# A change to a kernel

A Trainium2 kernel in raw Bass. Each change is traced through the code before it is run; then its result is given, and at the end why.

## The inputs

From the reference program:

~~~python
D_MODEL = 1024
BATCH = 1
SEQ = 256
DEPTH = 1
DEC_BATCH = 8
DEC_SEQ = 4
PAST_LEN = 2048
PAGE_SIZE = 128
D_RNN = D_MODEL
N_GATE_BLOCKS = 8
GATE_BLOCK = D_RNN // N_GATE_BLOCKS
CONV_A_WIDTH = 4
RG_C = 8.0
D_CONF = D_MODEL
CONF_WIDTH = 31
N_EXPERTS = 32
TOP_K = 4
D_EXPERT = D_MODEL
SWIGLU_LIMIT = 7.0
SWIGLU_ALPHA = 1.702
EPS = 1e-6
D_IN = D_RNN + 2 * D_CONF + 2 * D_MODEL
kernel_name = 'hawk_conformer_moe_parallel_step'
_drawn_inputs = setup_inputs
def setup_inputs(seed: int = 0) -> dict:
    key = jax.random.key(seed)
    ks = jax.random.split(key, 40)
    f32 = jnp.float32
    nrm = lambda k, shape, s: jax.random.normal(k, shape, f32) * s
    L = DEPTH
    lam_u = jax.random.uniform(ks[10], (L, D_RNN), f32, minval=0.9, maxval=0.999)
    lam_s = lam_u ** (1.0 / RG_C)
    return {
        'x_prompt': nrm(ks[0], (BATCH, SEQ, D_MODEL), 1.0),
        'x_sample': nrm(ks[1], (DEC_BATCH, DEC_SEQ, D_MODEL), 1.0),
        'state_conv_a': nrm(ks[2], (L, DEC_BATCH, CONV_A_WIDTH - 1, D_RNN), 1.0),
        'state_h': nrm(ks[3], (L, DEC_BATCH, D_RNN), 0.5),
        'state_conf': nrm(ks[4], (L, DEC_BATCH, CONF_WIDTH - 1, D_CONF), 0.5),
        'g_mix': 1.0 + nrm(ks[5], (L, D_MODEL), 0.02),
        'w_in': nrm(ks[6], (L, D_MODEL, D_IN), D_MODEL ** -0.5),
        'w_conv_a': nrm(ks[7], (L, CONV_A_WIDTH, D_RNN), CONV_A_WIDTH ** -0.5),
        'b_conv_a': nrm(ks[8], (L, D_RNN), 0.02),
        'w_rg_a': nrm(ks[9], (L, N_GATE_BLOCKS, GATE_BLOCK, GATE_BLOCK), GATE_BLOCK ** -0.5),
        'b_rg_a': nrm(ks[11], (L, D_RNN), 0.02),
        'w_rg_x': nrm(ks[12], (L, N_GATE_BLOCKS, GATE_BLOCK, GATE_BLOCK), GATE_BLOCK ** -0.5),
        'b_rg_x': nrm(ks[13], (L, D_RNN), 0.02),
        'rg_lambda': jnp.log(lam_s) - jnp.log1p(-lam_s),
        'w_conf_dw': nrm(ks[14], (L, CONF_WIDTH, D_CONF), CONF_WIDTH ** -0.5),
        'b_conf_dw': nrm(ks[15], (L, D_CONF), 0.02),
        'g_conf_ln': 1.0 + nrm(ks[16], (L, D_CONF), 0.02),
        'b_conf_ln': nrm(ks[17], (L, D_CONF), 0.02),
        'w_conf_pw': nrm(ks[18], (L, D_CONF, D_MODEL), D_CONF ** -0.5),
        'b_conf_pw': nrm(ks[19], (L, D_MODEL), 0.02),
        'w_out': nrm(ks[20], (L, D_MODEL, D_MODEL), D_MODEL ** -0.5),
        'g_ffn': 1.0 + nrm(ks[21], (L, D_MODEL), 0.02),
        'w_router': nrm(ks[22], (L, D_MODEL, N_EXPERTS), D_MODEL ** -0.5),
        'b_router': nrm(ks[23], (L, N_EXPERTS), 0.01),
        'w_gate': nrm(ks[24], (L, N_EXPERTS, D_MODEL, D_EXPERT), D_MODEL ** -0.5),
        'b_gate': nrm(ks[25], (L, N_EXPERTS, D_EXPERT), 0.02),
        'w_up': nrm(ks[26], (L, N_EXPERTS, D_MODEL, D_EXPERT), D_MODEL ** -0.5),
        'b_up': nrm(ks[27], (L, N_EXPERTS, D_EXPERT), 0.02),
        'w_down': nrm(ks[28], (L, N_EXPERTS, D_EXPERT, D_MODEL), D_EXPERT ** -0.5),
        'b_down': nrm(ks[29], (L, N_EXPERTS, D_MODEL), 0.02),
        'g_final': 1.0 + nrm(ks[30], (D_MODEL,), 0.02),
    }
def setup_inputs(seed=0):
    import zlib
    import numpy as np
    out = dict(_drawn_inputs(seed))
    spreads = {}
    factors = {'b_rg_a': 12.833,
     'b_conf_ln': 3.131,
     'b_router': 3.109,
     'b_gate': 6.605,
     'b_up': 8.0,
     'b_down': 6.285,
     'g_final': 21.28,
     'b_rg_x': 5.056}
    for name, (base, spread) in spreads.items():
        noise = np.random.default_rng([zlib.crc32(name.encode()), seed]).standard_normal(out[name].shape)
        drawn = base * np.exp(spread * noise) if base else spread * noise
        out[name] = __import__('jax').numpy.asarray(drawn.astype(out[name].dtype))
    for name, factor in factors.items():
        out[name] = (out[name] * factor).astype(out[name].dtype)
    return out
~~~

## The kernel

This version passes the check below. Parts that the changes do not touch are left out, as marked.

~~~python
from contextlib import ExitStack
import numpy as np
import concourse.bass as bass
from concourse import mybir
from concourse.alu_op_type import AluOpType as ALU
ACT = mybir.ActivationFunctionType
F32 = mybir.dt.float32
BF16 = mybir.dt.bfloat16
I32 = mybir.dt.int32
AX_X = mybir.AxisListType.X
P = 128
D = 1024
NT = D // P
T_P = 256
SEQS, STEPS = 8, 4
T_S = SEQS * STEPS
T = T_P + T_S
TILES = 3
T_PAD = TILES * P
KA, KC = 4, 31
HA, HC = KA - 1, KC - 1
E = 32
CAP = 64
EPS = 1e-6
RG_C = 8.0
LIMIT, ALPHA = 7.0, 1.702
W_DW, W_CA, B_CA, B_RA, B_RX, LAM, B_DW, G_LN, B_LN, B_PW = 0, 31, 35, 36, 37, 38, 39, 40, 41, 42
N_PAR = 43
SLOTS = 6
KQ = NT // 2
SLOT = 4096
MIX_CHUNKS = 14
EARLY = 8
AHEAD = 5
TILE_ORDER = (2, 0, 1)
BK_GU, BK_D, BK_X, BK_SEL, BK_HT, BK_OUT = 0, 2, 3, 4, 5, 6
BANKS = 7
OUT_BANKS = (BK_OUT, BK_GU, BK_SEL)
# ... lines 39 to 63 left out
JOBS = mixer_jobs()
JOB = {name: j for j, (name, _) in enumerate(JOBS)}
def emptied_before(j, who):
    return sum(w == who for _, w in JOBS[:j + 1])
def build(nc, A, O):
    with ExitStack() as ctx:
        def sb(name, shape, dt=F32):
            return ctx.enter_context(nc.sbuf_tensor(name, shape, dt))
        def sem(name):
            return ctx.enter_context(nc.semaphore(name))
        ring = sb("ring", [P, SLOTS, SLOT])
        acc = sb("acc", [P, TILES, D])
# ... lines 76 to 80 left out
        g_ffn = sb("g_ffn_c", [P, NT])
        ident = sb("ident", [P, P])
# ... lines 83 to 89 stand in the diff
        ones_h = sb("ones_h", [P, P], BF16)
        h0 = sb("h0", [P, NT, SEQS])
        stat = sb("stat", [P, 8 * TILES])
# ... lines 93 to 103 left out
        at = [0]
# ... lines 105 to 148 left out
        at[0] = 0
        h_tok = take(SLOT)[:, 0:TILES * D].rearrange("p (i d) -> p i d", i=TILES)
        h_cm_w = take(NT * T_PAD)
# ... lines 152 to 157 stand in the diff
        x_e_w = take(2 * NT * CAP)
        x_e = x_e_w.rearrange("p (k b s) -> p k b s", b=2, k=NT)
        hid_t_w = take(2 * NT * CAP)
        hid_t = hid_t_w.rearrange("p (b k q s) -> p b k q s", b=2, k=KQ, q=2)
        st_h = hid_t_w[:, 0:D]
        h_rest = hid_t_w[:, 0:D]
        y_e = take(D)
# ... lines 165 to 172 left out
        sel_w = sel_w_w.rearrange("p (i d s) -> p i d s", i=TILES, d=2)
        inv_b = sel_w_w[:, 0:3 * P // 2].bitcast(BF16).rearrange("p (s t) -> p s t", s=3)
        inv_r = sel_w_w[:, 3 * P // 2:3 * P // 2 + P]
        sel_t = take(T_PAD)
        lgr = sel_t[:, 0:TILES * (E + 4)].rearrange("p (i e) -> p i e", i=TILES)
        pick = take(2 * 2 * CAP // 2).bitcast(BF16).rearrange("p (b m s) -> p b m s", b=2, m=2)
# ... lines 179 to 184 left out
        ps = ctx.enter_context(nc.psum_tensor("ps", [P, 8, 512], F32))
# ... lines 186 to 197 left out
        s_part = sem("bias_parts_steps")
        s_btab = sem("bias_tables_ready")
        s_zrow = sem("spare_rows_cleared")
        s_gfin = sem("g_final_row_loaded")
        s_gps = sem("g_final_half_spread")
        s_gsb = sem("g_final_half_in_sbuf")
# ... lines 204 to 210 left out
        used = sem("chunks_used")
        filled = sem("psum_filled")
# ... lines 213 to 219 left out
        s_sq = sem("squares_summed")
        s_ms = sem("mean_squares_ready")
        s_root = sem("roots_ready")
# ... lines 223 to 252 left out
        s_low = sem("h_low_parts_ready")
# ... lines 254 to 267 left out
        s_pickd = sem("down_bias_picks_ready")
        s_xg = sem("piece_inputs_gathered")
        s_xe = sem("piece_inputs_in_sbuf")
        s_gc = sem("gate_clamped")
# ... lines 272 to 278 stand in the diff
        s_htp = sem("hidden_turned")
        s_hts = sem("hidden_t_in_sbuf")
        s_stp = sem("selection_turned")
        s_sts = sem("selection_t_in_sbuf")
# ... lines 283 to 291 stand in the diff
        s_fin = sem("final_rows_ready")
        s_end = sem("results_stored")
        def flat(ap):
            n = len(ap.shape)
            return ap if n == 2 else ap.rearrange({3: "a b c -> (a b) c", 4: "a b c d -> (a b c) d"}[n])
# ... lines 297 to 301 left out
        w_down = A["w_down"][0].rearrange("e (q p k) n -> e q p (k n)", q=2, k=KQ)
        HALF = SLOT // 2
        def cols(t):
            return slice(t // KQ * 512 + t % KQ, (t // KQ + 1) * 512, KQ)
        def slot_half(n, h):
            return ring[:, n % SLOTS, h * HALF:(h + 1) * HALF]
# ... lines 308 to 315 left out
        def d_chunk(e, q):
            past = type(e) is not int or e > AHEAD or (e, q) == (AHEAD, 1)
# ... lines 318 to 323 stand in the diff
            return 32 * (n // SLOTS + 1) - (16 if n % SLOTS == 0 else 0)
        def slot_of(m):
            return (MIX_CHUNKS + m) % SLOTS
# ... lines 327 to 342 left out
        def more_pieces(eng, most, piece, before=None, after=None):
            with eng.If(most > CAP):
                done = eng.alloc_register("pieces_done")
                eng.reg_mov(done, 0)
                with eng.Fori(1, -(-T // CAP)) as r:
                    if before is not None:
                        before(r)
                    with eng.Fori(0, E) as e:
                        count = eng.value_load(counts[0:1, bass.ds(e, 1)], min_val=0, max_val=T)
                        with eng.If(count > r * CAP):
                            piece(e, eng.snap(done), r)
                            eng.reg_add(done, done, 1)
                if after is not None:
                    after()
        with nc.Block() as block:
            @block.sync
            def _(sp):
# ... lines 360 to 453 left out
                most = longest(sp)
# ... lines 455 to 459 left out
                with sp.Fori(EARLY + 2, E) as e:
                    for q in range(4):
# ... lines 462 to 484 stand in the diff
                pool.memset(tri[:], 1.0).then_inc(s_seed, 1)
                pool.memset(ones[:], 1.0 / D).then_inc(s_const, 1)
# ... lines 487 to 496 left out
                pool.tensor_tensor(cntf[:, 0:E], ident[:, 0:E], ident[:, E:2 * E], ALU.add).then_inc(s_seed, 1)
                pool.wait_ge(s_seed, 3)
                pool.tensor_tensor(bias_rows[:], cntf[:, 0:E], ident[:, 2 * E:3 * E], ALU.add).then_inc(s_const, 1)
                pool.wait_ge(s_va[1], 16)
                for name, r, n in (("w_conf_dw", W_DW, KC), ("w_conv_a", W_CA, KA), ("b_conv_a", B_CA, 1),
                                   ("b_rg_a", B_RA, 1), ("b_rg_x", B_RX, 1), ("rg_lambda", LAM, 1), ("b_conf_dw", B_DW, 1),
# ... lines 503 to 509 stand in the diff
                                       A[("b_gate", "b_up", "b_down")[m]][0]).then_inc(s_bias[m], 16)
                def split_bias(m):
                    pool.wait_ge(s_bias[m], 48)
                    for s in range(3):
                        n = (3 - s) * E
                        ins = pool.tensor_copy(bias[0:n, m, :], raw_bias[m][0:n, :])
                        if s == 2:
# ... lines 517 to 527 stand in the diff
                        v = vx[:, cc, HC:HC + T_P]
# ... lines 529 to 549 left out
                        split_bias(c // 2 - 1)
# ... lines 551 to 556 stand in the diff
                pool.tensor_copy(new_cols[:, :, R_VS:R_XP].rearrange("p c (s t) -> p c s t", s=SEQS),
# ... lines 558 to 562 left out
                for c in range(1, NT):
# ... lines 564 to 567 left out
                    pool.tensor_tensor(v_sum, vc[:, 0, :] if c == 1 else v_sum, vc[:, c, :], ALU.add).then_inc(s_vsum, 1)
                for c in range(1, NT):
# ... lines 570 to 572 left out
                    pool.tensor_tensor(v_sq[0], v_sq[0], v_sq[c], ALU.add).then_inc(s_vsq, 1)
# ... lines 574 to 583 stand in the diff
                act.dma_start(g_mix[:], A["g_mix"][0].rearrange("(p k) -> p k", k=NT)).then_inc(s_gain, 16)
                act.dma_start(acc[0:T_S, 2, :], flat(A["x_sample"])).then_inc(s_x[2], 16)
                act.wait_ge(s_const, 1)
                act.activation(stat[:, 8 * TILES - 1:], ones[:, 0:1], ACT.Sqrt)
                def empty(name):
                    act.wait_ge(filled, JOB[name] + 1)
                    return bank(JOB[name])
                def square(i, dst, sums):
                    act.activation(dst, acc[:, i, :], ACT.Square, accum_out=stat[:, sums + i:sums + i + 1]).then_inc(s_sq, 1)
                def root(i, n, means):
                    act.wait_ge(s_ms, n)
                    act.activation(stat[:, means + 3 + i:means + 4 + i], stat[:, means + i:means + i + 1],
                                   ACT.Sqrt).then_inc(s_root, 1)
# ... lines 597 to 770 left out
                def expert(e, b, pair):
                    if b == 0:
                        selection(pair - 1)
                    turned(e - 1, 1 - b)
                    sigmoid(e)
                    if type(e) is not int or e < E - 1:
                        output(e - 1, 1 - b, d_chunk(e - 1, 1))
# ... lines 778 to 837 stand in the diff
                def fill(name):
                    j = JOB[name]
# ... lines 840 to 1069 left out
                def gather_pair(e, half):
                    if half == 0:
                        pe.wait_ge(s_sel, e)
                        if type(e) is int and e == 2:
                            pe.wait_ge(s_split, 2 * TILES)
                            pe.wait_ge(s_low, TILES)
                            pe.wait_ge(s_zrow, 1)
                    pe.wait_ge(s_xe, e + half)
                    gather_half(BK_X, half)
                def gate_up_bias(k, b, m, bk=BK_GU):
                    if m == 0:
                        pe.wait_ge(s_pick, k + 1)
# ... lines 1082 to 1089 stand in the diff
                        for h in range(2):
                            if h == 0 and t == KQ // 2 and halves:
# ... lines 1092 to 1095 left out
                def gate_up_chunk(b, q, slot, fill, bk=BK_GU, last=None, halves=False):
                    pe.wait_ge(landed[slot], fill)
                    gate_up_rows(b, q, ring[:, slot, :], q % 2 == 1 if last is None else last, bk, halves).then_inc(used, 1)
                def gate_up(k, b, slots, fills, spread=None, early_waits=None, paired=True):
                    gate_up_bias(k, b, 0)
                    pe.wait_ge(s_xe, k + (2 - b if paired else 1))
                    for q in range(4):
# ... lines 1103 to 1109 stand in the diff
                def turn_selection(k, g):
# ... lines 1111 to 1116 left out
                def hidden_ready(k):
                    pe.wait_ge(s_hid, k + 1)
                    if not (type(k) is int and k == 0):
                        pe.wait_ge(s_hts, k)
# ... lines 1121 to 1124 left out
                def down_bias(k, b, bk=BK_D):
                    pe.wait_ge(s_hts, k + 1)
                    pe.wait_ge(s_pickd, k + 1)
                    if not (type(k) is int and k == 0):
                        if bk == BK_D:
                            pe.wait_ge(s_y, k)
# ... lines 1131 to 1138 stand in the diff
                            ins = nc.tensor.matmul(ps[h * CAP:(h + 1) * CAP, bk, :], hid_t[:, b, k % KQ, k // KQ, :],
                                                   w[:, h * 512:(h + 1) * 512], start=False, stop=(k == NT - 1))
                    return ins
                def down_chunk(b, q, slot, fill, bk=BK_D):
                    pe.wait_ge(landed[slot], fill)
                    rows = [ring[:, slot, t * D:(t + 1) * D] for t in range(4)]
                    down_rows(b, 4 * q, rows, bk).then_inc(used, 1)
                def down(k, b, slots, fills, gathered=None):
                    for q in range(2):
# ... lines 1148 to 1154 left out
                        elif type(k) is int and (k, q) == (0, 1):
                            pe.wait_ge(s_fdr, 32)
                            pe.wait_ge(landed[slots[q]], fills[q])
                            here = [ring[:, slots[q], t * D:(t + 1) * D] for t in range(2)]
# ... lines 1159 to 1165 stand in the diff
                    if bk is None:
# ... lines 1167 to 1176 stand in the diff
                                                   y_e[:, c * 256:(c + 1) * 256], start=True, stop=True)
                    ins.then_inc(s_sc, 1)
# ... lines 1179 to 1202 left out
                slots, fills = slots_from(0, 7), fills_from(0, 7)
# ... lines 1204 to 1216 left out
                for q in range(2, 4):
                    gate_up_chunk(1, q, slots[3 + q], fills[3 + q], BK_OUT)
                hidden_ready(0)
# ... lines 1220 to 1232 stand in the diff
                            down_bias(EARLY, 1 - b)
                            pe.wait_ge(s_early, 96)
                            down_rows(1 - b, 0, early_down[0:4])
                            gather_pair(e + 1, 1)
                            down_rows(1 - b, 4, early_down[4:]).then_inc(s_dearly, 1)
                        else:
                            down(e - 1, 1 - b, *ring_place(d_chunk, e - 1, 2, since), gathered=e + 1 if b else None)
# ... lines 1240 to 1258 stand in the diff
                hidden_ready(E - 1)
                turn_selection(E - 1, E // 2 - 1)
# ... lines 1261 to 1299 stand in the diff
                pe.wait_ge(s_hts, E)
# ... lines 1301 to 1312 stand in the diff
                    gather(k, 0)
                    gate_up(k, 0, slots_from(N_CHUNKS, 4), fills_from(N_CHUNKS, 4, n), paired=False)
                    hidden_ready(k)
                    turn_selection(k, g)
# ... lines 1317 to 1324 stand in the diff
                def link(ins):
                    steps[0] += 1
                    ins.then_inc(ord_v, 1)
                    dve.wait_ge(ord_v, steps[0])
                def full(name):
                    dve.wait_ge(filled, JOB[name] + 1)
# ... lines 1331 to 1337 left out
                def mean_square(i, n, sums):
                    m = sums + 3 + i
                    dve.wait_ge(s_sq, n)
                    V.tensor_scalar(stat[:, m:m + 1], stat[:, m - 3:m - 2], 1.0 / D, EPS, ALU.mult, ALU.add).then_inc(s_ms, 1)
                def inverse(i, n, sums):
                    m = sums + 3 + i
                    dve.wait_ge(s_root, n if n <= TILES else n + 1)
                    link(V.reciprocal(stat[:, m + 6:m + 7], stat[:, m + 3:m + 4]))
                    return stat[:, m + 6:m + 7]
# ... lines 1347 to 1639 left out
                def hidden(k):
# ... lines 1641 to 1644 left out
                    V.scalar_tensor_tensor(hid, u_e, 1.0, g_e, ALU.add, ALU.mult).then_inc(s_prod, 1)
# ... lines 1646 to 1666 stand in the diff
# ... lines 1667 to 1698 left out
# ... lines 1699 to 1704 stand in the diff
                        add_tile(pair - 1, 0)
# ... lines 1706 to 1736 left out
                def last_add(i, c):
                    g = E // 2 - 1
                    if c == 0:
                        dve.wait_ge(s_sca, i + 1)
# ... lines 1741 to 1768 stand in the diff
                    take_inputs(k, 0)
                    clamp_gate(k, N_CHUNKS + 6 * n + 1)
# ... lines 1771 to 1791 stand in the diff
# ... lines 1792 to 1808 left out
~~~

## The check

Each version is built for the chip and then run in the instruction-level simulator with its race detector on. The run must end, and the outputs must be finite and agree with the reference within bounds. A version can fail by a data race, a semaphore race, a deadlock, NaN or inf, wrong values, a read of memory that it has not written, or a refusal by the build. The simulator fills memory that was never written with NaN and refuses most reads of bytes that still belong to an earlier tile.

## Change 1, to the kernel above

~~~diff
--- before.py
+++ after.py
@@ -83,7 +83,10 @@
         ones = sb("ones", [P, P])
         slot_no = sb("slot_no", [P, CAP])
         bias_rows = sb("bias_rows", [P, E], BF16)
-        bias = sb("bias", [P, 3, D], BF16)
+        bias_w = sb("bias", [P, 3 * D // 2])
+        bias = bias_w[:, :].bitcast(BF16).rearrange("p (m n) -> p m n", m=3)
+        BR = 3 * E
+        gain_row = bias_w[BR:BR + 1, 0:D]
         st_rows = sb("st_rows", [P, D])
         tri = sb("tri", [P, P], BF16)
         tri_s = sb("tri_s", [P, P], BF16)
@@ -152,6 +155,9 @@
         h_cm = h_cm_w.rearrange("p (i k t) -> p i k t", i=TILES, k=NT)
         spare = ws[:, 0:SLOT]
         g_fin = ws[:, SLOT:SLOT + D]
+        acc_s = acc[:, 2, 0:256]
+        g_fin_s = acc[:, 2, 256:512]
+        same_token = acc[:, 2, 512:512 + P]
         w_rg_w = w_rg[:].rearrange("p m c n -> p (m c n)")
         h_split = take(3 * 2 * D // 2).bitcast(BF16).rearrange("p (s i d) -> p s i d", s=3, i=2)
         h_rows = take(D // 2).bitcast(BF16)
@@ -272,7 +278,6 @@
         s_uc = sem("up_clamped")
         s_gu0 = sem("first_gate_up_complete")
         s_dearly = sem("early_down_complete")
-        s_last = sem("last_rows_landed")
         s_sig = sem("gate_sigmoid_ready")
         s_prod = sem("gate_up_product_ready")
         s_hid = sem("hidden_ready")
@@ -283,9 +288,15 @@
         s_y = sem("piece_output_in_sbuf")
         s_sc = sem("output_spread_to_tokens")
         s_add = sem("output_added")
-        s_left = sem("last_left_columns_loaded")
-        s_right = sem("last_right_columns_upper_rows_loaded")
-        s_yb = sem("last_right_columns_in_sbuf")
+        s_lastd = [sem(f"last_down_{n}_loaded") for n in ("upper_half", "fifth_and_sixth_row", "seventh_row", "eighth_row")]
+        s_yb = sem("last_output_right_columns_in_sbuf")
+        s_pack = sem("sample_rows_packed")
+        s_same = sem("same_token_matrix_steps")
+        s_gains = sem("packed_gain_ready")
+        s_prem = sem("left_of_tile_1_times_gain")
+        s_dot = sem("sample_squares_summed")
+        s_fr = sem("final_factors_ready")
+        s_fina = sem("final_left_of_tile_1_ready")
         s_sca = sem("last_left_columns_spread")
         s_adda = sem("last_left_columns_added")
         s_sum = sem("output_complete")
@@ -318,6 +329,7 @@
             return 6 * e + 7 + q - later(e, EARLY) - past - (4 if type(e) is int and e == E - 1 else 0)
         N_CHUNKS = d_chunk(E - 1, 1) + 1
         SHORT = d_chunk(0, 1)
+        LAST_ROWS = [[(0, 4)], [(0, 2), (2, 3), (3, 4)]]
         BY_HALVES = range(SLOTS, 2 * SLOTS - 1)
         HALVED = [m for m in BY_HALVES if m != SHORT]
         def mix_landed(n):
@@ -462,23 +474,26 @@
                         load(e, gu_chunk(e, q), slot_of(gu_chunk(EARLY + 2, q)), "gu", q)
                     for q in range(2):
                         load(e - 1, d_chunk(e - 1, q), slot_of(d_chunk(EARLY + 1, q)), "d", q)
-                w_last = A["w_down"][0][E - 1].rearrange("(q p k) n -> q p k n", q=2, k=KQ)
-                for c in range(2):
-                    m = d_chunk(E - 1, c)
+                for q in range(2):
+                    m = d_chunk(E - 1, q)
                     sp.wait_ge(used, m - SLOTS + 1)
-                    for q in range(2):
-                        here = (s_right, s_last)[q] if c else s_left
-                        sp.dma_start(slot_half(MIX_CHUNKS + m, q).rearrange("p (k n) -> p k n", k=KQ),
-                                     w_last[q, :, :, c * 512:(c + 1) * 512]).then_inc(here, 16)
+                    for n, (lo, hi) in enumerate(LAST_ROWS[q]):
+                        sp.dma_start(ring[:, slot_of(m), lo * D:hi * D],
+                                     w_down[E - 1, q, :, lo * D:hi * D]).then_inc(s_lastd[q + n], 16)
                 def load_piece(e, n, r):
                     for q in range(6):
                         load(e, N_CHUNKS + 6 * n + q, slot_of(N_CHUNKS + q), "gu" if q < 4 else "d", q % 4)
-                more_pieces(sp, most, load_piece, after=lambda: sp.wait_ge(s_fin, 2 * TILES))
-                for i in range(TILES):
-                    sp.wait_ge(s_fin, i + 1)
-                    dst = O[0][0, i * P:(i + 1) * P, :] if i < 2 else flat(O[1])
-                    sp.dma_start(dst, h_tok[0:min(P, T - i * P), i, :]).then_inc(s_end, 16)
-                sp.wait_ge(s_end, 48)
+                more_pieces(sp, most, load_piece, after=lambda: sp.wait_ge(s_fin, 8))
+                for c in (1, 0):
+                    sp.wait_ge(s_fin, 2 - c)
+                    sp.dma_start(O[0][0, 0:P, c * 512:(c + 1) * 512], h_tok[:, 0, c * 512:(c + 1) * 512]).then_inc(s_end, 16)
+                sp.wait_ge(s_fin, 3)
+                sp.wait_ge(s_fina, 1)
+                sp.dma_start(O[0][0, P:2 * P, :], h_tok[:, 1, :]).then_inc(s_end, 16)
+                sp.wait_ge(s_fin, 4)
+                for c in range(4):
+                    sp.dma_start(flat(O[1])[:, c * 256:(c + 1) * 256], h_tok[c * T_S:(c + 1) * T_S, 2, 0:256]).then_inc(s_end, 16)
+                sp.wait_ge(s_end, 7 * 16)
             @block.gpsimd
             def _(pool):
                 pool.memset(ident[:], 0.0).then_inc(s_seed, 1)
@@ -503,7 +518,7 @@
                                    ("g_conf_ln", G_LN, 1), ("b_conf_ln", B_LN, 1), ("b_conf_pw", B_PW, 1)):
                     pool.dma_start(par_rows[r:r + n, :], A[name][0] if n > 1 else A[name]).then_inc(s_par, 16)
                 pool.wait_ge(s_scl, NT)
-                pool.memset(bias[:, :, :], 0.0)
+                pool.memset(bias_w[:, :], 0.0).then_inc(s_part, 1)
                 def load_bias(m):
                     for r in range(3):
                         pool.dma_start(raw_bias[m][r * E:(r + 1) * E, :],
@@ -517,11 +532,11 @@
                             ins.then_inc(s_btab, 1)
                             break
                         ins.then_inc(s_part, 1)
-                        pool.wait_ge(s_part, 4 * m + 2 * s + 1)
+                        pool.wait_ge(s_part, 4 * m + 2 * s + 2)
                         n -= E
                         pool.tensor_tensor(raw_bias[m][0:n, :], raw_bias[m][0:n, :], bias[0:n, m, :],
                                            ALU.subtract).then_inc(s_part, 1)
-                        pool.wait_ge(s_part, 4 * m + 2 * s + 2)
+                        pool.wait_ge(s_part, 4 * m + 2 * s + 3)
                 for c in range(0, NT, 2):
                     for cc in (c, c + 1):
                         pool.wait_ge(*((empt_a, EA(f"vb{cc}")) if cc else (s_sg0, 1)))
@@ -551,6 +566,8 @@
                     if c == 2:
                         pool.wait_ge(s_btab, 1)
                         load_bias(2)
+                pool.wait_ge(s_part, 1)
+                pool.dma_start(gain_row, A["g_final"].rearrange("(a d) -> a d", a=1)).then_inc(s_gfin, 16)
                 pool.dma_start(O[7][0][:, 0:HC - STEPS, :], A["state_conf"][0][:, STEPS:HC, :]).then_inc(s_store, 16)
                 pool.wait_ge(s_v, 2 * NT)
                 pool.tensor_copy(new_cols[:, :, 0:HC], vx[:, :, T_P:T_P + HC]).then_inc(s_new, 1)
@@ -574,10 +591,24 @@
                 pool.wait_ge(empt_a, EA("ho1"))
                 pool.dma_start(O[3][0], st_h[0:1, :]).then_inc(s_store, 16)
                 pool.dma_start(O[6][0], st_h[1:1 + SEQS, :]).then_inc(s_store, 16)
-                pool.wait_ge(filled, JOB["ht2b"] + 1)
-                pool.wait_ge(s_sq, TILES + 1)
-                pool.wait_ge(s_low, 1)
-                pool.dma_start(acc[T_S:T_S + 1, 2, :], A["g_final"].rearrange("(a d) -> a d", a=1)).then_inc(s_gfin, 16)
+                pool.wait_ge(s_pack, 1)
+                for n, (a, b) in enumerate(((ident[:, 0:T_S], ident[:, T_S:2 * T_S]),
+                                            (same_token[:, 0:T_S], ident[:, 2 * T_S:3 * T_S]),
+                                            (same_token[:, 0:T_S], ident[:, 3 * T_S:P]))):
+                    if n:
+                        pool.wait_ge(s_same, n)
+                    pool.tensor_tensor(same_token[:, 0:T_S], a, b, ALU.add).then_inc(s_same, 1)
+                pool.wait_ge(s_same, 3)
+                pool.tensor_copy(same_token[:, T_S:P].rearrange("p (c t) -> p c t", c=3),
+                                 same_token[:, 0:T_S].unsqueeze(1).to_broadcast([P, 3, T_S])).then_inc(s_same, 1)
+                pool.wait_ge(s_same, 4)
+                pool.wait_ge(s_gsb, 2)
+                for c in range(4):
+                    r = slice(c * T_S, (c + 1) * T_S)
+                    pool.tensor_copy(g_fin_s[r, :], g_fin[r, c * 256:(c + 1) * 256]).then_inc(s_gains, 1)
+                    pool.wait_ge(s_gains, c + 1)
+                pool.wait_ge(s_adda, 2)
+                pool.tensor_tensor(h_tok[:, 1, 0:512], acc[:, 1, 0:512], g_fin[:, 0:512], ALU.mult).then_inc(s_prem, 1)
                 pool.wait_ge(s_store, N_STORES)
             @block.scalar
             def _(act):
@@ -778,60 +809,65 @@
                 most = longest(act)
                 for e in range(2, EARLY + 2):
                     expert(e, e % 2, e // 2)
+                def gain_half(h):
+                    act.wait_ge(s_gps, h + 1)
+                    act.activation(g_fin[:, h * 512:(h + 1) * 512], ps[:, BK_X, :], ACT.Copy, scale=float(D)).then_inc(s_gsb, 1)
+                for h in range(2):
+                    gain_half(h)
                 with act.Fori(EARLY // 2 + 1, E // 2 - 1) as pair:
                     for b in range(2):
                         expert(pair * 2 + b, b, pair)
-                def gain_half(h):
-                    act.wait_ge(s_gps, h + 1)
-                    act.activation(g_fin[:, h * 512:(h + 1) * 512], ps[:, BK_X, :], ACT.Copy, scale=float(D)).then_inc(s_gsb, 1)
-                expert(E - 2, 0, E // 2 - 1)
-                gain_half(0)
-                expert(E - 1, 1, E // 2 - 1)
-                gain_half(1)
+                for e in range(E - 2, E):
+                    expert(e, e % 2, e // 2)
                 selection(E // 2 - 1)
                 turned(E - 1, 1)
                 output(E - 2, 0, d_chunk(E - 2, 1))
-                def last_output(c, halves, done):
-                    act.wait_ge(used, d_chunk(E - 1, c) + 1)
-                    for h in halves:
-                        ins = act.copy(y_e[CAP:2 * CAP, c * 512 + h * 256:c * 512 + (h + 1) * 256],
-                                       ps[h * CAP:(h + 1) * CAP, (BK_X, BK_D)[c], 0:256])
-                    ins.then_inc(done, 1)
                 act.activation(stat[:, 8 * TILES - 1:], ones[:, 0:1], ACT.Sqrt)
-                last_output(0, (0, 1), s_y)
-                last_output(1, (0,), s_yb)
+                act.wait_ge(used, d_chunk(E - 1, 1) + 1)
+                act.copy(y_e[CAP:2 * CAP, 0:512], ps[0:CAP, BK_X, :]).then_inc(s_y, 1)
                 def piece(e, n, r):
                     sigmoid(E + n)
                     selection(E // 2 + n)
                     turned(E + n, 0)
                     output(E + n, 0, N_CHUNKS + 6 * n + 5)
-                def last_square(i, c):
-                    if c == 0:
-                        act.wait_ge(s_adda, i + 1)
-                    else:
-                        act.wait_ge(s_add, TILES * (E // 2 - 1) + i + 1)
-                    at = (12, 0)[c] + i
-                    ins = act.activation(h_tok[:, i, c * 512:(c + 1) * 512], acc[:, i, c * 512:(c + 1) * 512], ACT.Square,
-                                         accum_out=stat[:, at:at + 1])
-                    if c == 1:
-                        ins.then_inc(s_sq, 1)
-                def last_root(i):
-                    act.wait_ge(s_ms, 2 * TILES + i + 1)
-                    act.activation(stat[:, 6 + i:7 + i], stat[:, 3 + i:4 + i], ACT.Sqrt, scale=1.0 / D).then_inc(s_root, 1)
-                last_square(0, 0)
-                last_square(1, 0)
-                last_square(0, 1)
-                last_square(1, 1)
-                last_root(0)
-                last_square(2, 0)
-                last_root(1)
-                last_square(2, 1)
-                last_root(2)
+                junk_l = h_tok[:, 2, 256:768]
+                def square_left(i):
+                    act.wait_ge(s_adda, i + 1)
+                    if i:
+                        act.wait_ge(s_sq, 2 * TILES + 1)
+                    act.activation(junk_l, acc[:, i, 0:512], ACT.Square, accum_out=stat[:, 12 + i:13 + i]).then_inc(s_sq, 1)
+                def square_right(i):
+                    act.wait_ge(s_add, TILES * (E // 2 - 1) + i + 1)
+                    act.activation(h_tok[:, i, 512:1024], acc[:, i, 512:1024], ACT.Square,
+                                   accum_out=stat[:, i:i + 1]).then_inc(s_sq, 1)
+                def square_samples():
+                    act.activation(h_tok[:, 2, 768:1024], acc_s, ACT.Square, accum_out=stat[:, 15:16]).then_inc(s_sq, 1)
+                def last_root(i, total, squares, means):
+                    act.wait_ge(s_sq, squares)
+                    act.wait_ge(s_ms, means)
+                    act.activation(stat[:, 6 + i:7 + i], total, ACT.Sqrt, scale=1.0 / D, bias=stat[:, 3 + i:4 + i]).then_inc(s_root, 1)
+                square_left(0)
+                square_right(0)
+                square_left(1)
+                last_root(0, stat[:, 0:1], 2 * TILES + 2, 2 * TILES + 2)
+                square_right(1)
+                last_root(1, stat[:, 1:2], 2 * TILES + 4, 2 * TILES + 3)
+                act.wait_ge(s_add, TILES * (E // 2))
+                square_samples()
+                act.wait_ge(s_fr, 2)
+                act.wait_ge(s_prem, 1)
+                act.activation(h_tok[:, 1, 0:512], h_tok[:, 1, 0:512], ACT.Copy, scale=stat[:, 10:11]).then_inc(s_fina, 1)
+                act.wait_ge(s_dot, 1)
+                last_root(2, ps[:, BK_HT, 0:1], 2 * TILES + 5, 2 * TILES + 1)
                 def norm_again():
                     act.wait_ge(s_sum, 1)
-                    for i in range(TILES):
-                        square(i, h_tok[:, i, :], 0)
-                        root(i, 3 * TILES + i + 1, 3)
+                    for i in range(2):
+                        act.activation(h_tok[:, i, :], acc[:, i, :], ACT.Square, accum_out=stat[:, i:i + 1]).then_inc(s_sq, 1)
+                    square_samples()
+                    for i in range(2):
+                        last_root(i, stat[:, i:i + 1], 3 * TILES + 5, 2 * TILES + 3)
+                    act.wait_ge(s_dot, 2)
+                    last_root(2, ps[:, BK_HT, 0:1], 3 * TILES + 5, 2 * TILES + 3)
                 more_pieces(act, most, piece, after=norm_again)
             @block.tensor
             def _(pe):
@@ -1082,8 +1118,8 @@
                     if not (type(k) is int and k < 2):
                         pe.wait_ge((s_gc, s_uc)[m], k)
                     for h in range(2):
-                        nc.tensor.matmul(ps[h * CAP:(h + 1) * CAP, bk + m, :], pick[:, b, 0, :],
-                                         bias[:, m, h * 512:(h + 1) * 512], start=True, stop=False)
+                        nc.tensor.matmul(ps[h * CAP:(h + 1) * CAP, bk + m, :], pick[0:BR, b, 0, :],
+                                         bias[0:BR, m, h * 512:(h + 1) * 512], start=True, stop=False)
                 def gate_up_rows(b, q, w, last=False, bk=BK_GU, halves=False):
                     w = w.rearrange("p (k n) -> p k n", k=KQ)
                     for t in range(KQ):
@@ -1103,7 +1139,7 @@
                         if q == 2:
                             gate_up_bias(k, b, 1)
                         gate_up_chunk(b, q, slots[q], fills[q])
-                        if spread is not None and q < TILES:
+                        if spread is not None and q < (TILES if early_waits is not None else TILES - 1):
                             if q == TILES - 1:
                                 early_waits()
                             spread(q)
@@ -1131,8 +1167,8 @@
                         else:
                             pe.wait_ge(s_xe, k + 1)
                     for h in range(2):
-                        nc.tensor.matmul(ps[h * CAP:(h + 1) * CAP, bk, :], pick[:, b, 1, :],
-                                         bias[:, 2, h * 512:(h + 1) * 512], start=True, stop=False)
+                        nc.tensor.matmul(ps[h * CAP:(h + 1) * CAP, bk, :], pick[0:BR, b, 1, :],
+                                         bias[0:BR, 2, h * 512:(h + 1) * 512], start=True, stop=False)
                 def down_rows(b, k0, rows, bk=BK_D):
                     for k, w in enumerate(rows, k0):
                         for h in range(2):
@@ -1159,7 +1195,7 @@
                             down_rows(b, 4, here + first_down_rows).then_inc(used, 1)
                         else:
                             down_chunk(b, q, slots[q], fills[q])
-                def spread_tile(k, g, i, rows=P, bk=None):
+                def spread_tile(k, g, i, bk=None):
                     if i == 0:
                         pe.wait_ge(s_y, k + 1)
                         pe.wait_ge(s_sts, g + 1)
@@ -1167,10 +1203,10 @@
                         bk = BK_OUT
                         if not (type(g) is int and g == 0 and i == 0):
                             pe.wait_ge(s_add, TILES * g + i)
-                    if i < 2 or rows < P:
+                    if i < 2:
                         for h in range(2):
-                            ins = nc.tensor.matmul(ps[:, bk + h, :], sel_t[0:rows, i * P:(i + 1) * P],
-                                                   y_e[0:rows, h * 512:(h + 1) * 512], start=True, stop=True)
+                            ins = nc.tensor.matmul(ps[:, bk + h, :], sel_t[:, i * P:(i + 1) * P],
+                                                   y_e[:, h * 512:(h + 1) * 512], start=True, stop=True)
                     else:
                         for c in range(4):
                             ins = nc.tensor.matmul(ps[c * T_S:(c + 1) * T_S, bk, 0:256], sel_t[:, 2 * P:T],
@@ -1220,13 +1256,18 @@
                 turn_hidden(0)
                 down(0, 0, *ring_place(d_chunk, 0, 2, None), 2)
                 def expert(e, b, pair, since=None):
+                    last = type(e) is int and e == E - 1
                     gate_up(e, b, *ring_place(gu_chunk, e, 4, since),
                             (lambda i: spread_tile(e - 2, pair - 1, i)) if b else None,
-                            (lambda: hidden_ready(e - 1)) if b else None)
+                            (lambda: hidden_ready(e - 1)) if b and not last else None)
                     if b == 0:
                         hidden_ready(e - 1)
                         turn_selection(e - 1, pair - 1)
+                    if last:
+                        hidden_ready(e - 1)
                     turn_hidden(e - 1)
+                    if last:
+                        spread_tile(e - 2, pair - 1, 2)
                     if type(e) is not int or e < E - 1:
                         if type(e) is int and e - 1 == EARLY:
                             gather_pair(e + 1, 0)
@@ -1240,19 +1281,17 @@
                 most = longest(pe)
                 for e in range(2, EARLY + 2):
                     expert(e, e % 2, e // 2)
+                pe.wait_ge(s_gfin, 16)
+                pe.wait_ge(s_xe, EARLY + 4)
+                for h in range(2):
+                    nc.tensor.matmul(ps[:, BK_X, :], ones[BR:BR + 1, :], gain_row[:, h * 512:(h + 1) * 512],
+                                     start=True, stop=True).then_inc(s_gps, 1)
+                    pe.wait_ge(s_gsb, h + 1)
                 with pe.Fori(EARLY // 2 + 1, E // 2 - 1) as pair:
                     for b in range(2):
                         expert(pair * 2 + b, b, pair, pair * 2 + (b - (EARLY + 2)))
-                def spread_gain(h):
-                    if h:
-                        pe.wait_ge(s_gsb, h)
-                    nc.tensor.matmul(ps[:, BK_X, :], ones[T_S:T_S + 1, :], acc[T_S:T_S + 1, 2, h * 512:(h + 1) * 512],
-                                     start=True, stop=True).then_inc(s_gps, 1)
-                expert(E - 2, 0, E // 2 - 1)
-                pe.wait_ge(s_gfin, 16)
-                spread_gain(0)
-                expert(E - 1, 1, E // 2 - 1)
-                spread_gain(1)
+                for e in range(E - 2, E):
+                    expert(e, e % 2, e // 2)
                 slots, fills = ring_place(d_chunk, E - 2, 2, None)
                 down_bias(E - 2, 0)
                 down_chunk(0, 0, slots[0], fills[0])
@@ -1261,39 +1300,17 @@
                 turn_hidden(E - 1)
                 down_chunk(0, 1, slots[1], fills[1])
                 slots, fills = ring_place(d_chunk, E - 1, 2, None)
-                last_ps = (BK_X, BK_D)
-                def last_down(c, q):
-                    w = ring[:, slots[c], q * HALF:(q + 1) * HALF].rearrange("p (k n) -> p k n", k=KQ)
-                    for k in range(KQ):
-                        for h in range(2):
-                            ins = nc.tensor.matmul(ps[h * CAP:(h + 1) * CAP, last_ps[c], 0:256], hid_t[:, 1, k, q, :],
-                                                   w[:, k, h * 256:(h + 1) * 256], start=False, stop=(q == 1 and k == KQ - 1))
-                    return ins
-                def last_bias(c):
-                    for h in range(2):
-                        at = c * 512 + h * 256
-                        nc.tensor.matmul(ps[h * CAP:(h + 1) * CAP, last_ps[c], 0:256], pick[:, 1, 1, :],
-                                         bias[:, 2, at:at + 256], start=True, stop=False)
+                down_bias(E - 1, 1, BK_X)
+                for q in range(2):
+                    for n, (lo, hi) in enumerate(LAST_ROWS[q]):
+                        pe.wait_ge(s_lastd[q + n], 16)
+                        ins = down_rows(1, KQ * q + lo, [ring[:, slots[q], t * D:(t + 1) * D] for t in range(lo, hi)], BK_X)
+                    ins.then_inc(used, 1)
                 def last_spread(i, c):
                     n = min(P, T - i * P)
                     ins = nc.tensor.matmul(ps[0:n, OUT_BANKS[i] + c, :], sel_t[:, i * P:i * P + n],
                                            y_e[:, c * 512:(c + 1) * 512], start=True, stop=True)
                     ins.then_inc((s_sca, s_sc)[c], 1)
-                pe.wait_ge(s_hts, E)
-                pe.wait_ge(s_pickd, E)
-                pe.wait_ge(s_xe, E)
-                pe.wait_ge(s_gsb, 2)
-                last_bias(0)
-                pe.wait_ge(s_left, 32)
-                for q in range(2):
-                    ins = last_down(0, q)
-                ins.then_inc(used, 1)
-                pe.wait_ge(s_y, E - 1)
-                last_bias(1)
-                pe.wait_ge(s_right, 16)
-                last_down(1, 0)
-                pe.wait_ge(s_last, 16)
-                last_down(1, 1).then_inc(used, 1)
                 pe.wait_ge(s_gc, E)
                 pe.wait_ge(s_uc, E)
                 pe.wait_ge(s_add, TILES * (E // 2 - 1))
@@ -1301,12 +1318,16 @@
                 pe.wait_ge(s_sts, E // 2)
                 pe.wait_ge(s_y, E)
                 last_spread(0, 0)
+                pe.wait_ge(s_yb, 1)
+                last_spread(0, 1)
                 last_spread(1, 0)
-                pe.wait_ge(s_yb, 2)
-                last_spread(0, 1)
                 last_spread(1, 1)
-                last_spread(2, 0)
-                last_spread(2, 1)
+                spread_tile(E - 1, E // 2 - 1, 2, bk=BK_SEL)
+                def sum_samples(squares):
+                    pe.wait_ge(s_same, 4)
+                    pe.wait_ge(s_sq, squares)
+                    nc.tensor.matmul(ps[:, BK_HT, 0:1], same_token, stat[:, 15:16], start=True, stop=True).then_inc(s_dot, 1)
+                sum_samples(2 * TILES + 5)
                 def piece(e, n, r):
                     k, g = E + n, E // 2 + n
                     pe.wait_ge(s_add, TILES * g)
@@ -1317,8 +1338,8 @@
                     turn_hidden(k)
                     down(k, 0, slots_from(N_CHUNKS + 4, 2), fills_from(N_CHUNKS + 4, 2, n))
                     for i in range(TILES):
-                        spread_tile(k, g, i, rows=CAP)
-                more_pieces(pe, most, piece)
+                        spread_tile(k, g, i)
+                more_pieces(pe, most, piece, after=lambda: sum_samples(3 * TILES + 5))
             @block.vector
             def _(dve):
                 steps = [0]
@@ -1646,21 +1667,19 @@
                     dve.wait_ge(s_prod, k + 1)
                     dve.wait_ge(s_sig, k + 1)
                     V.tensor_tensor(hid, hid, sig_e, ALU.mult).then_inc(s_hid, 1)
-                def add_tile(g, i, bk=BK_OUT, whole=False):
+                def add_tile(g, i, bk=BK_OUT):
                     dve.wait_ge(s_sc, TILES * g + (i + 1))
                     if not (type(g) is int and g == 0):
                         dve.wait_ge(s_add, TILES * g + (i - TILES + 1))
-                    if i < 2 or whole:
+                    if i < 2:
                         ins = V.tensor_tensor(acc[:, i, :], ps[:, bk:bk + 2, :].rearrange("p h n -> p (h n)"),
                                               acc[:, i, :], ALU.add)
                     else:
-                        for c in range(4):
-                            a = acc[0:T_S, 2, c * 256:(c + 1) * 256]
-                            ins = V.tensor_tensor(a, ps[c * T_S:(c + 1) * T_S, bk, 0:256], a, ALU.add)
+                        ins = V.tensor_tensor(acc_s, ps[:, bk, 0:256], acc_s, ALU.add)
                     ins.then_inc(s_add, 1)
-                def add_output(g, whole=False):
+                def add_output(g):
                     for i in range(TILES):
-                        add_tile(g, i, whole=whole)
+                        add_tile(g, i)
                 dve.wait_ge(s_fac, 1)
                 for h in (1, 0):
                     ks = slice(4 * h, 4 * h + 4)
@@ -1699,6 +1718,13 @@
                 for b in range(2):
                     select(2 + b, b, rank)
                 select_weighted(0, 0, 0, rank)
+                for c in range(1, 4):
+                    src = c if c < 3 else 0
+                    ins = V.tensor_copy(acc[c * T_S:(c + 1) * T_S, 2, 0:256],
+                                        acc[src * T_S:(src + 1) * T_S, 2, c * 256:(c + 1) * 256])
+                link(ins)
+                V.memset(stat[:, 5:6], EPS).then_inc(s_ms, 1)
+                V.memset(acc[:, 2, 256:D], 0.0).then_inc(s_pack, 1)
                 def expert(e, b, pair):
                     adds = b == 1 and not (type(pair) is int and pair == 0)
                     if adds:
@@ -1741,28 +1767,25 @@
                     else:
                         dve.wait_ge(s_sc, TILES * g + i + 1)
                     dve.wait_ge(s_add, TILES * g)
-                    n = min(P, T - i * P)
-                    a = acc[0:n, i, c * 512:(c + 1) * 512]
-                    V.tensor_tensor(a, ps[0:n, OUT_BANKS[i] + c, :], a, ALU.add).then_inc((s_adda, s_add)[c], 1)
-                def last_mean(i):
-                    dve.wait_ge(s_sq, 2 * TILES + i + 1)
-                    V.tensor_scalar(stat[:, 3 + i:4 + i], stat[:, i:i + 1], stat[:, 12 + i:13 + i], D * EPS, ALU.add,
-                                    ALU.add).then_inc(s_ms, 1)
+                    a = acc[:, i, c * 512:(c + 1) * 512]
+                    V.tensor_tensor(a, ps[:, OUT_BANKS[i] + c, :], a, ALU.add).then_inc((s_adda, s_add)[c], 1)
+                def left_mean(i, squares):
+                    dve.wait_ge(s_sq, squares)
+                    V.tensor_scalar(stat[:, 3 + i:4 + i], stat[:, 12 + i:13 + i], 1.0 / D, EPS, ALU.mult, ALU.add).then_inc(s_ms, 1)
                 dve.wait_ge(used, d_chunk(E - 1, 1) + 1)
-                V.tensor_copy(y_e[CAP:2 * CAP, 768:1024], ps[CAP:2 * CAP, BK_D, 0:256]).then_inc(s_yb, 1)
+                V.tensor_copy(y_e[CAP:2 * CAP, 512:1024], ps[CAP:2 * CAP, BK_X, :]).then_inc(s_yb, 1)
                 last_add(0, 0)
+                last_add(0, 1)
+                left_mean(0, 2 * TILES + 1)
                 last_add(1, 0)
-                last_add(0, 1)
                 last_add(1, 1)
-                last_mean(0)
-                last_add(2, 0)
-                last_add(2, 1)
-                last_mean(1)
+                add_tile(E // 2 - 1, 2, BK_SEL)
                 def next_ranks(r):
                     dve.wait_ge(s_cnt, r)
                     V.tensor_scalar(rnk2[:, :, :], rnk2[:, :, :], -float(CAP), None, ALU.add).then_inc(s_cnt, 1)
                 def piece(e, n, r):
                     k = E + n
+                    dve.wait_ge(s_fina, 1)
                     dve.wait_ge(s_cnt, r + 1)
                     select(e, 0, rnk2)
                     pick_gate_up(e, 0)
@@ -1771,21 +1794,40 @@
                     clamp_up(k, N_CHUNKS + 6 * n + 3)
                     hidden(k)
                     select_weighted(e, 0, E // 2 + n, rnk2)
-                    add_output(E // 2 + n, True)
-                def norm_rows(i, n):
-                    V.scalar_tensor_tensor(h_tok[:, i, :], acc[:, i, :], inverse(i, n, 0), g_fin, ALU.mult,
-                                           ALU.mult).then_inc(s_fin, 1)
+                    add_output(E // 2 + n)
+                def final_factor(i, roots):
+                    dve.wait_ge(s_root, roots)
+                    V.reciprocal(stat[:, 9 + i:10 + i], stat[:, 6 + i:7 + i]).then_inc(s_fr, 1)
+                def norm_rows(i, cols, factors):
+                    dve.wait_ge(s_fr, factors)
+                    rows = h_tok[:, i, cols]
+                    if i == 2:
+                        V.scalar_tensor_tensor(rows, acc_s, stat[:, 11:12], g_fin_s, ALU.mult, ALU.mult).then_inc(s_fin, 1)
+                    else:
+                        V.scalar_tensor_tensor(rows, acc[:, i, cols], stat[:, 9 + i:10 + i], g_fin[:, cols], ALU.mult,
+                                               ALU.mult).then_inc(s_fin, 1)
                 def norm_again():
-                    dve.wait_ge(s_fin, TILES)
-                    V.memset(stat[:, 12:13], 0.0).then_inc(s_sum, 1)
-                    for i in range(TILES):
-                        mean_square(i, 3 * TILES + i + 1, 0)
-                        norm_rows(i, 3 * TILES + i + 1)
-                dve.wait_ge(s_gsb, 2)
-                norm_rows(0, 2 * TILES + 1)
-                last_mean(2)
-                norm_rows(1, 2 * TILES + 2)
-                norm_rows(2, 2 * TILES + 3)
+                    dve.wait_ge(s_fin, 4)
+                    for i in range(2):
+                        ins = V.memset(stat[:, 3 + i:4 + i], EPS)
+                    ins.then_inc(s_sum, 1)
+                    for n, i in enumerate((0, 1, 2)):
+                        final_factor(i, 3 * TILES + n + 2)
+                        norm_rows(i, slice(0, 256 if i == 2 else D), TILES + n + 1)
+                    dve.wait_ge(s_fin, 7)
+                    V.memset(stat[:, 12:13], 0.0).then_inc(s_fin, 1)
+                LEFT, RIGHT = slice(0, 512), slice(512, D)
+                final_factor(0, 2 * TILES + 2)
+                norm_rows(0, RIGHT, 1)
+                left_mean(1, 2 * TILES + 3)
+                norm_rows(0, LEFT, 1)
+                final_factor(1, 2 * TILES + 3)
+                norm_rows(1, RIGHT, 2)
+                final_factor(2, 2 * TILES + 4)
+                dve.wait_ge(s_gains, 4)
+                norm_rows(2, slice(0, 256), 3)
+                dve.wait_ge(s_stp, E // 2)
+                V.memset(sel_w[:, :, 1, :], 0.0)
                 more_pieces(dve, most, piece, next_ranks, norm_again)
 _INS = ["x_prompt", "x_sample", "state_conv_a", "state_h", "state_conf", "g_mix", "w_in", "w_conv_a", "b_conv_a",
         "w_rg_a", "b_rg_a", "w_rg_x", "b_rg_x", "rg_lambda", "w_conf_dw", "b_conf_dw", "g_conf_ln", "b_conf_ln",
~~~

### Trace

1. The hunks in order.
- Allocation: `bias` becomes a bf16 view of f32 `bias_w`; `gain_row` is row 96, `bias_w[96:97, 0:1024]`.
- Views in `acc[:, 2, :]`: `acc_s` 0:256, `g_fin_s` 256:512, `same_token` 512:640.
- Semaphores: `s_last`, `s_left`, `s_right` go; `s_lastd`, `s_pack`, `s_same`, `s_gains`, `s_prem`, `s_dot`, `s_fr`, `s_fina` come.
- SP: last down weights load by whole rows in four DMAs; seven output stores.
- Pool: `s_part` shifts by one; gain DMA moves early; it builds `same_token`, packs the gain and multiplies tile 1's left half.
- ACT: gain copies follow expert 9; the tail is rewritten.
- PE: bias matmuls use K=96; gain matmuls follow expert 9; the last tile 2 spread moves; the last down runs in BK_X; `sum_samples` is added.
- DVE: tile 2 is packed over 128 partitions; adds, factors and final rows are rewritten; `sel_w` half is cleared.

2. `bias_w` holds 1536 f32, the bytes of 3*1024 bf16, so space is unchanged. The tables fill rows 0:96 (`n = (3 - s) * E`), and both operands of the bias matmuls are now cut to `0:BR`, so the gain in row 96 never enters a sum. For m=0: memset gives `s_part` 1, copy 2 (wait 2), subtract 3 (wait 3), copy 4, subtract 5; m=1 begins with 6 = 4+2. The gain DMA waits `s_part` 1, hence follows the memset. These agree.

3. Gain matmul: `ones[96:97, :]` and `gain_row` both start at partition 96, K=1. Is row 96 a legal tile start? The Trainium skill's TensorE page names starts 0/32/64/96 for operands. The value is g/1024 times 1024, exact. PE waits `s_gfin` 16 and `s_xe` 12. `gather_pair(10, ·)` is the last use of BK_X before it, and `gate_up(10)` waits `s_xe` 10+2 anyway, so this wait asks nothing new of the copier. Each half waits `s_gsb`, so ACT has read the bank before it is rewritten.

4. ACT meets `gain_half` after `expert(9)`, which needs only PE work up to expert 9. PE stops for `s_gsb` after expert 9. No cycle arises.

5. `g_fin` lies at `ws[:, SLOT:SLOT+D]`, over the start of `h_cm_w`, and is now written some twenty experts earlier. Could early-loaded down weights share those bytes? PE reads `early_down` in expert 9, before the gain matmul that raises `s_gps`; matmuls complete in order per the Trainium skill's TensorE page, so ACT's write follows. Later users between experts 10 and 30 do not appear in printed lines; the left-out allocation is not decisive against it.

6. Packing: c=1 copies `acc[32:64, 2, 256:512]`, c=2 `acc[64:96, 2, 512:768]`, c=3 `acc[0:32, 2, 768:1024]`. Do rows 32:96 hold sample copies? The printed DMA fills only `acc[0:T_S, 2, :]`; the lines producing the rest are left out. Printed hints: `h_rows` is one bf16 [P, D] for tile 2 beside a three-part `h_split` for two tiles, so three parts of 32 rows fit 96 partitions, and `s_zrow` clears "spare rows". That layout wants replicas in 0:96, exactly the `src = c if c < 3 else 0` choice. It stays an inference.

7. Order of the pack: the copies are on DVE, `link(ins)` waits for the last, then the memset of 256:D runs. The removed Pool code waited `s_sq` 4, `s_low` 1 and `ht2b` before touching row 32. DVE itself waits `s_sq` in `mean_square`; the low parts need a tensor subtraction, and the printed tail of Pool has none, so DVE is the likely writer. The line is left out, with no printed conflict.

8. `same_token`: Pool waits `s_pack` 1. Sums of `ident[:, 0:32]`, `32:64`, `64:96`, `96:128` give 1 where p%32 equals the column; waits 1, 2, 3 then the broadcast, 4. Row c*32+t thus sums the four quarters of token t. `g_fin_s` row block c takes columns c*256 after `s_gsb` 2. DVE waits `s_gains` 4.

9. `add_tile` for i=2 is now one add over 128 partitions of bank 6, columns 0:256; the spread writes partitions c*32 with `y_e` columns c*256, matching `acc_s`. The first add comes after the pack in DVE order.

10. Last expert: `early_waits` is None, so q<2 spreads tiles 0 and 1. Then `hidden_ready(30)`, `turn_hidden(30)`, `spread_tile(29, 14, 2)`. Can DVE sit in the tile 2 add while PE needs it? `hidden_ready(30)` came before that spread in the old order too, and `turn_hidden` feeds ACT, which does not wait on this add. No cycle in printed lines.

11. Last down: `LAST_ROWS` gives `s_lastd` 0 for q=0 and 1, 2, 3 for q=1, each one 16. Row k of `w_down` pairs with `hid_t[:, b, k % KQ, k // KQ, :]`, as in `down_chunk`. `used` rises once per chunk. `down_bias(31, 1, BK_X)` waits `s_hts` 32 and, through the printed `else`, `s_xe` 32. Output: left half in partitions 0:64 (ACT), right in 64:128 (DVE), separate quadrants, so no collision.

12. Spreads: order (0,0), `s_yb` 1, (0,1), (1,0), (1,1), tile 2 in bank 4. `s_sc` goes 46, 47, 48; `s_sca` 1, 2. `last_add(0,1)` wants 46, tile 2 wants 48 with `s_add` 45. Banks 6/7, 0/1, 4 are free through `s_add` 45, `s_gc`/`s_uc` 32, `s_sts` 16. `sum_samples` uses bank 5, freed by `s_hts` 32.

13. Norm counts. `s_sq`: 6, then left0 7, right0 8, left1 9, right1 10, samples 11. `left_mean` wants 7 and 9; roots want 8 and 10; `sum_samples` 11. `s_ms`: 6, EPS memset 7, means 8 and 9; roots want 8, 9 and, for samples, 7. `s_root` begins at 7 (the `n + 1` in `inverse`), so 8, 9, 10 fit. Root 0 is sqrt(right/D + left/D + EPS), correct; tile 2 uses bank 5 with bias `stat[:, 5]` = EPS.

14. Deadlock at the tail: ACT waits `s_fr` 2 before root 2; DVE reaches `final_factor(1)` after root 1, already issued. ACT also waits `s_prem`, which needs `s_adda` 2 and the Pool chain. None needs root 2.

15. `h_tok` overlaps: `junk_l` is tile 2 256:768, rewritten only after `s_sq` 7; samples use 768:1024; the final rows 0:256. Tile 1 left is Pool, then ACT after `s_prem`, then SP after `s_fina`. The right halves follow the squares through the roots. DVE lost its `s_gsb` wait; PE's `s_gsb` waits precede the `used` that DVE waits on, so `g_fin` is ordered.

16. Stores: `s_fin` 1 is tile 0 right, 2 left, 3 tile 1 right, 4 samples; SP's waits match, and seven DMAs give 112. The final `sel_w` memset waits `s_stp` 16. In pieces, sel half d=1 is zero, so full-row spreads add nothing; `s_fin` reaches 8, `s_sq` 14, `s_root` 13.

17. No printed line yields a fault. The riskiest access is the pack's read of `acc[32:96, 2, :]`; no printed line closes it, only the three-part layout with its `src` choice supports it. If it failed, values would be wrong. Forecast: pass, with that reservation.

Verdict before the run: it passes the check (chance of passing: 75 in 100).

### Result

The version passed the check.

## Why change 1 passed

A near version failed with a data race:

~~~text
PsumBankConflict: PSUM bank conflict (core 0): Activation READ(ps) and the earlier DVE READ(ps) both use PSUM bank 3, partitions 0-31, and nothing orders them: the earlier instruction is DVE instruction #962 and engine Activation is only synchronized with DVE instructions through #961.
Prior Instruction I-5923 : DVE TensorCopy wait:S[chunks_used]>=188 out=[dt.float32@ws_set+1430272:[[22144, 64], [1, 256]]] in=[dt.float32@ps_set+1792:[[4096, 64], [1, 256]]]  update:S[last_output_left_columns_half_in_sbuf]++1
[cut]
~~~

From that version to this one:

~~~diff
--- before.py
+++ after.py
@@ -290,6 +290,5 @@
         s_add = sem("output_added")
         s_lastd = [sem(f"last_down_{n}_loaded") for n in ("upper_half", "fifth_and_sixth_row", "seventh_row", "eighth_row")]
-        s_yl = sem("last_output_left_columns_half_in_sbuf")
-        s_yr = sem("last_output_right_columns_in_sbuf")
+        s_yb = sem("last_output_right_columns_in_sbuf")
         s_pack = sem("sample_rows_packed")
         s_same = sem("same_token_matrix_steps")
@@ -826,6 +825,5 @@
                 act.activation(stat[:, 8 * TILES - 1:], ones[:, 0:1], ACT.Sqrt)
                 act.wait_ge(used, d_chunk(E - 1, 1) + 1)
-                act.copy(y_e[CAP:2 * CAP, 0:256], ps[0:CAP, BK_X, 0:256]).then_inc(s_y, 1)
-                act.copy(y_e[CAP:2 * CAP, 512:768], ps[CAP:2 * CAP, BK_X, 0:256]).then_inc(s_yr, 1)
+                act.copy(y_e[CAP:2 * CAP, 0:512], ps[0:CAP, BK_X, :]).then_inc(s_y, 1)
                 def piece(e, n, r):
                     sigmoid(E + n)
@@ -1320,7 +1318,6 @@
                 pe.wait_ge(s_sts, E // 2)
                 pe.wait_ge(s_y, E)
-                pe.wait_ge(s_yl, 1)
                 last_spread(0, 0)
-                pe.wait_ge(s_yr, 2)
+                pe.wait_ge(s_yb, 1)
                 last_spread(0, 1)
                 last_spread(1, 0)
@@ -1777,6 +1774,5 @@
                     V.tensor_scalar(stat[:, 3 + i:4 + i], stat[:, 12 + i:13 + i], 1.0 / D, EPS, ALU.mult, ALU.add).then_inc(s_ms, 1)
                 dve.wait_ge(used, d_chunk(E - 1, 1) + 1)
-                V.tensor_copy(y_e[CAP:2 * CAP, 256:512], ps[0:CAP, BK_X, 256:512]).then_inc(s_yl, 1)
-                V.tensor_copy(y_e[CAP:2 * CAP, 768:1024], ps[CAP:2 * CAP, BK_X, 256:512]).then_inc(s_yr, 1)
+                V.tensor_copy(y_e[CAP:2 * CAP, 512:1024], ps[CAP:2 * CAP, BK_X, :]).then_inc(s_yb, 1)
                 last_add(0, 0)
                 last_add(0, 1)
~~~

The place most easily broken is the evacuation of the last down output from bank 3, `BK_X`, which two engines read at once after the same wait, `used` at `d_chunk(E - 1, 1) + 1`. In this version each engine keeps to its own partitions: ACT runs `act.copy(y_e[CAP:2 * CAP, 0:512], ps[0:CAP, BK_X, :])`, partitions 0 to 63, and DVE runs `V.tensor_copy(y_e[CAP:2 * CAP, 512:1024], ps[CAP:2 * CAP, BK_X, :])`, partitions 64 to 127. No quadrant is shared.

The near version split by columns instead: DVE's copy of `ps[0:CAP, BK_X, 256:512]` ran unordered beside ACT's reads of bank 3. The message names that DVE copy (64 partitions, 256 columns, increment of `last_output_left_columns_half_in_sbuf`) and an Activation read of partitions 0-31. The Activation instruction is likely the copy of `ps[0:CAP, BK_X, 0:256]`; the message does not print it.

The rule comes from the message and from the Trainium skill's PSUM page: two engines may not access one bank × 32-partition quadrant at once, reads against reads and disjoint columns included, while different quadrants are free. PE's consumers stay ordered by `s_y` and `s_yb`.

On a chip. No chip run of this version is shown, and a pass in the simulator leaves that open.

The trace in hindsight. Step 11 decided it: "separate quadrants, so no collision" is exactly what the near version lacked.

The wait for 12 in step 3 is the one that `gate_up(10)` makes next anyway, and the counts of steps 13 and 14 hold; "root 2" in step 14 is the root of the sample rows.

Steps 5, 6, 7 rested on left-out lines; the result settles in the simulator that tile 2's rows hold usable copies and that early `g_fin` is not overwritten wrongly.

To carry over. When two engines share the evacuation of one PSUM bank after the same wait, check that the split is by 32-partition quadrant and not by column, even when both only read.
